# A change to a kernel

A Trainium2 kernel in Tile. Each change is traced through the code before it is run; then its result is given, and at the end why.

## The inputs

From the reference program:

~~~python
D_MODEL = 2048
BATCH = 1
SEQ = 256
DEPTH = 1
GLA_HEADS = 4
GLA_DK = D_MODEL // 8
GLA_DV = D_MODEL // 4
GLA_KEY_W = GLA_HEADS * GLA_DK
GLA_VAL_W = GLA_HEADS * GLA_DV
GLA_GATE_RANK = 16
GLA_GATE_TAU = 16.0
GLA_CHUNK = 64
CONV_CH = D_MODEL
CONV_WIDTH = 31
FFN_HIDDEN = (8 * D_MODEL + 3 * 256 - 1) // (3 * 256) * 256
RMS_EPS = 1e-6
LN_EPS = 1e-5
IN_SPLITS = (GLA_KEY_W, GLA_KEY_W, GLA_VAL_W, GLA_VAL_W, GLA_GATE_RANK, 2 * CONV_CH, 2 * D_MODEL)
IN_W = sum(IN_SPLITS)
kernel_name = 'hybrid_gla_conformer_conv_gated_merge'
_drawn_inputs = setup_inputs
def setup_inputs(seed: int = 0) -> dict:
    key = jax.random.key(seed)
    ks = jax.random.split(key, 19)
    L = DEPTH
    def nrm(k, shape, scale):
        return jax.random.normal(k, shape, jnp.float32) * scale
    return {
        'x': nrm(ks[0], (BATCH, SEQ, D_MODEL), 1.0),
        'norm_mix': 1.0 + nrm(ks[1], (L, D_MODEL), 0.02),
        'w_in': nrm(ks[2], (L, D_MODEL, IN_W), D_MODEL ** -0.5),
        'w_alpha2': nrm(ks[3], (L, GLA_GATE_RANK, GLA_KEY_W), GLA_GATE_RANK ** -0.5),
        'b_alpha2': nrm(ks[4], (L, GLA_KEY_W), 0.02),
        'gla_norm': 1.0 + nrm(ks[5], (L, GLA_VAL_W), 0.02),
        'w_o_gla': nrm(ks[6], (L, GLA_VAL_W, D_MODEL), GLA_VAL_W ** -0.5),
        'conv_w': nrm(ks[7], (L, CONV_WIDTH, CONV_CH), CONV_WIDTH ** -0.5),
        'conv_b': nrm(ks[8], (L, CONV_CH), 0.02),
        'conv_norm_g': 1.0 + nrm(ks[9], (L, CONV_CH), 0.02),
        'conv_norm_b': nrm(ks[10], (L, CONV_CH), 0.02),
        'w_pw2': nrm(ks[11], (L, CONV_CH, D_MODEL), CONV_CH ** -0.5),
        'b_pw2': nrm(ks[12], (L, D_MODEL), 0.02),
        'w_out': nrm(ks[13], (L, D_MODEL, D_MODEL), D_MODEL ** -0.5),
        'norm_ffn': 1.0 + nrm(ks[14], (L, D_MODEL), 0.02),
        'w_gate': nrm(ks[15], (L, D_MODEL, FFN_HIDDEN), D_MODEL ** -0.5),
        'w_up': nrm(ks[16], (L, D_MODEL, FFN_HIDDEN), D_MODEL ** -0.5),
        'w_down': nrm(ks[17], (L, FFN_HIDDEN, D_MODEL), FFN_HIDDEN ** -0.5),
        'norm_final': 1.0 + nrm(ks[18], (D_MODEL,), 0.02),
    }
def setup_inputs(seed=0):
    import zlib
    import numpy as np
    out = dict(_drawn_inputs(seed))
    spreads = {}
    factors = {'norm_mix': 3.376,
     'b_alpha2': 8.0,
     'gla_norm': 8.0,
     'conv_b': 16.455,
     'conv_norm_g': 56.408,
     'conv_norm_b': 62.876,
     'b_pw2': 42.136,
     'norm_ffn': 11.474,
     'norm_final': 8.073}
    for name, (base, spread) in spreads.items():
        noise = np.random.default_rng([zlib.crc32(name.encode()), seed]).standard_normal(out[name].shape)
        drawn = base * np.exp(spread * noise) if base else spread * noise
        out[name] = __import__('jax').numpy.asarray(drawn.astype(out[name].dtype))
    for name, factor in factors.items():
        out[name] = (out[name] * factor).astype(out[name].dtype)
    return out
~~~

## The kernel

This version passes the check below.

~~~python
from contextlib import ExitStack, nullcontext
from collections import deque
import concourse.bass as bass
from concourse import mybir
from concourse.masks import make_identity
from concourse._compat import with_exitstack
F32 = mybir.dt.float32
F32R = mybir.dt.float32r
AF = mybir.ActivationFunctionType
ALU = mybir.AluOpType
P = 128
T = 256
D = 2048
KT = D // P
HID = 5632
HT = HID // P
CW = 31
H = 4
NB = 512
Q0, K0, V0, R0, A0, U0, G0, GA0, GB0 = 0, 1024, 2048, 4096, 6144, 6160, 8208, 10256, 12304
P_MIX, P_CB, P_LG, P_LB, P_PB, P_GN, P_NF, P_BA = [i * 16 for i in range(8)]
LOOK = 4
RAW = 3
NA = 44
NPERS = 16
NF = 38
NX = 6
SEVEN = (3, 7)
NS = 8
WARM = 10
BUD, BG, BO = 1.22, 0.95, 1.05
@with_exitstack
def trunk(ctx: ExitStack, tc, xT, par, convw, ws, wal2, nfin, out):
    nc = tc.nc
    cpool = ctx.enter_context(tc.tile_pool(name="cpool", bufs=1))
    pers = ctx.enter_context(tc.tile_pool(name="pers", bufs=NPERS))
    wpool = ctx.enter_context(tc.tile_pool(name="wpool", bufs=LOOK + 1))
    dpool = ctx.enter_context(tc.tile_pool(name="dpool", bufs=1, space=bass.MemoryType.DRAM))
    mx = ExitStack()
    apool = mx.enter_context(tc.tile_pool(name="apool", bufs=NA, reuse_waits="tile"))
    tpool = mx.enter_context(tc.tile_pool(name="tpool", bufs=8, reuse_waits="tile"))
    ffn = {}
    pacc = ctx.enter_context(tc.tile_pool(name="pacc", bufs=8, space=bass.MemoryType.PSUM))
    uid = [0]
    def nm(s):
        uid[0] += 1
        return f"{s}_{uid[0]}"
    def atile(shape, dt=F32, s="a"):
        if ffn:
            return ffn["f"].tile(shape, dt, tag="f", name=nm(s))
        return apool.tile(shape, dt, tag="a", name=nm(s))
    def ttile(s="t"):
        if ffn:
            return atile([P, T], F32, s)
        return tpool.tile([P, T], F32, tag="t", name=nm(s))
    def ptile(dt=F32, s="p"):
        return pers.tile([P, NB], dt, tag="p", name=nm(s))
    def misc(shape=(P, 512)):
        return pacc.tile(list(shape), F32, tag="acc", name=nm("m"))
    v, sc, pe = nc.vector, nc.scalar, nc.tensor
    pr = cpool.tile([P, 8 * 16], F32, tag="pr", name="pr")
    nc.scalar.dma_start(pr, par)
    ones = cpool.tile([P, P], F32, tag="ones", name="ones")
    v.memset(ones, 1.0 / D)
    onesh = cpool.tile([P, P], F32, tag="onesh", name="onesh")
    v.memset(onesh, 1.0 / 512)
    eps6 = cpool.tile([P, 1], F32, tag="eps6", name="eps6")
    v.memset(eps6, 1e-6)
    eps5 = cpool.tile([P, 1], F32, tag="eps5", name="eps5")
    v.memset(eps5, 1e-5)
    ident = cpool.tile([P, P], F32, tag="ident", name="ident")
    make_identity(nc, ident)
    warm = misc()
    for i in range(WARM):
        pe.matmul(warm[:, 0:P], lhsT=ones, rhs=ones, start=True, stop=True)
    cw = cpool.tile([P, KT, CW], F32, tag="cw", name="cw")
    wa = []
    alr = cpool.tile([16, T], F32, tag="alr", name="alr")
    rstd = cpool.tile([P, T], F32, tag="rstd", name="rstd")
    dummy = cpool.tile([P, 1], F32, tag="dummy", name="dummy")
    ss = cpool.tile([P, 2, 5], F32, tag="ss", name="ss")
    def pcol(off, i):
        return pr[:, off + i:off + i + 1]
    def split(dst, src):
        sc.copy(dst[:, 0:T], src)
        v.tensor_tensor(dst[:, T:2 * T], src, dst[:, 0:T].bitcast(F32), op=ALU.subtract)
    tick = [0]
    order = {}
    done = set()
    class Work:
        def __init__(self):
            self.steps, self.last = deque(), 0
        def add(self, cost, fn, delay=0):
            self.steps.append((cost, fn, delay))
        def mark(self, name):
            self.add(0.0, lambda: done.add(name))
        def ready(self):
            return self.steps and self.last + self.steps[0][2] <= tick[0]
        def step(self):
            cost, fn, _ = self.steps.popleft()
            with ExitStack() as es:
                for e in "vp":
                    if e in order:
                        es.enter_context(tc.issue_after(order[e]))
                fn()
            self.last = tick[0]
            return cost
        def drain(self, name):
            while name not in done:
                self.step()
    conv_w_, gla_w_ = Work(), Work()
    credit = [0.0]
    def pump(amount):
        tick[0] += 1
        credit[0] = min(credit[0] + amount, 3.0)
        while credit[0] > 0 and (gla_w_.ready() or conv_w_.ready()):
            q = gla_w_ if gla_w_.ready() else conv_w_
            credit[0] -= q.step()
    blocks = []
    def add_block(width, nk, form, xs, evac, before=None, budget=BUD):
        blocks.append(dict(width=width, nk=nk, form=form, xs=xs, evac=evac,
                           before=before, budget=budget))
    loads = []
    staged = {}
    nload = [0]
    raws = {}
    def load_next():
        i = nload[0]
        if i >= len(loads):
            half_ahead()
            return
        nload[0] += 1
        g, e, n, k, kp, width = loads[i]
        first = i < len(blocks[0]["chunks"])
        if 0 < i and first:
            x_load(k, kp)
        if first or e == 0:
            size = n if first else 2 * n
            raw = (atile([P, NB], s="raw") if kp == 1 else
                   wpool.tile([P, 4 * NB], F32, tag="raw", name=nm("raw"), bufs=RAW))
            with tc.issue_after(order["s"]) if "s" in order else nullcontext():
                d = nc.sync.dma_start(raw[:, 0:size], ws[g, :, e:e + size])
            raws["t"] = raw
            if i == 0:
                order["s"] = d.ins
        r0 = 0 if first else e
        r = raws["t"][:, r0:r0 + n]
        if i == 0:
            x_load(k, kp)
        hi, lo = (wpool.tile([P, kp, width], F32R, tag=t, name=nm(t)) for t in ("hi", "lo"))
        fl = lambda t: t.rearrange("p k n -> p (k n)")
        order["a"] = sc.copy(fl(hi), r).ins
        gs = [x_gain(j) for j in range(k, k + kp)] if first else []
        order["v"] = v.tensor_tensor(fl(lo), r, fl(hi).bitcast(F32), op=ALU.subtract).ins
        for x in gs:
            XU.append(atile([P, 2 * T], F32R, "xu"))
            with tc.issue_after(order["a"]), tc.issue_after(order["v"]):
                split(XU[-1], x)
        staged[i] = (hi, lo)
    def run_blocks():
        group = 0
        for b in blocks:
            b["first"] = len(loads)
            kp = 2 * NB // b["width"]
            b["chunks"] = [(k, kp) for k in range(0, b["nk"], kp)]
            if b is blocks[0]:
                b["chunks"] = [(k, 1) for k in range(NS)] + b["chunks"][NS // 2:]
            for k, kp in b["chunks"]:
                at = k * b["width"]
                loads.append((group + at // (4 * NB), at % (4 * NB), kp * b["width"], k, kp, b["width"]))
            group += b["nk"] * b["width"] // (4 * NB)
        for b in blocks:
            if b["before"]:
                b["before"]()
            nch = len(b["chunks"])
            nt = b["width"] // P if b["form"] != "A" else 2
            acc = {}
            def part(c, n):
                hi, lo = staged[b["first"] + c]
                if c == 0:
                    acc[n] = pacc.tile([P, NB], F32, tag="acc", name=nm("acc"))
                a = acc[n]
                k0, kp = b["chunks"][c]
                for kk in range(kp):
                    k = k0 + kk
                    st, en = k == 0, k == b["nk"] - 1
                    x = b["xs"]()[k]
                    if b["form"] == "A":
                        xh, xl = x[n] if isinstance(x, list) else (
                            x[:, i * T + n * P:i * T + (n + 1) * P] for i in range(2))
                        pe.matmul(a, lhsT=xh, rhs=hi[:, kk, :], start=st, stop=False)
                        pe.matmul(a, lhsT=xh, rhs=lo[:, kk, :], start=False, stop=False)
                        last = pe.matmul(a, lhsT=xl, rhs=hi[:, kk, :], start=False, stop=en)
                    else:
                        xh, xl = x[:, 0:T], x[:, T:2 * T]
                        wh = hi[:, kk, n * P:(n + 1) * P]
                        wl = lo[:, kk, n * P:(n + 1) * P]
                        if b["form"] == "M":
                            pe.matmul(a, lhsT=wh, rhs=x, start=st, stop=False)
                            last = pe.matmul(a[:, T:2 * T], lhsT=wl, rhs=xh, start=False, stop=en)
                        else:
                            a1 = a[:, 0:T]
                            pe.matmul(a1, lhsT=wh, rhs=xh, start=st, stop=False)
                            pe.matmul(a1, lhsT=wh, rhs=xl, start=False, stop=False)
                            last = pe.matmul(a1, lhsT=wl, rhs=xh, start=False, stop=en)
                order["p"] = last.ins
                if c == nch - 1:
                    b["evac"](n, acc.pop(n))
            for c in range(nch):
                while nload[0] + halves[0] <= b["first"] + c + LOOK:
                    load_next()
                for n in range(nt):
                    part(c, n)
                del staged[b["first"] + c]
                pump(b["budget"])
    def merged_sum(a, bias=None):
        t1 = ttile("ms")
        if bias is None:
            sc.copy(t1, a[:, 0:T])
        else:
            sc.activation(t1, a[:, 0:T], AF.Identity, bias=bias)
        t2 = ttile("mt")
        v.tensor_tensor(t2, a[:, T:2 * T], t1, op=ALU.add)
        return t2
    def rms_bcast(dst, acc_t, mat, eps):
        m = misc()
        pe.matmul(m[:, 0:T], lhsT=mat, rhs=acc_t, start=True, stop=True)
        s = ttile("rs")
        sc.activation(s, m[:, 0:T], AF.Sqrt, bias=eps)
        v.reciprocal(dst, s)
    xp = []
    XU = []
    X = []
    ssum = []
    def x_load(k0, kp):
        if k0 % 2 == 0:
            xp.append(atile([P, 2, T], s="x"))
        with tc.issue_after(order["s"]):
            d = nc.sync.dma_start(xp[-1][:, k0 % 2:k0 % 2 + kp, :], xT[:, k0:k0 + kp, :])
        order["s"] = d.ins
    def x_gain(k):
        g = ttile("xg")
        v.tensor_scalar(g, xp[k // 2][:, k % 2, :], pcol(P_MIX, k), None, op0=ALU.mult)
        return g
    def x_sq(i):
        def f():
            q = atile([P, 2, T], s="sq")
            sc.activation(q, xp[i], AF.Square)
            if ssum:
                o = atile([P, 2, T], s="ssum")
                v.tensor_tensor(o, ssum[-1], q, op=ALU.add)
                ssum.append(o)
            else:
                ssum.append(q)
        return f
    def x_fold():
        f = ttile("sf")
        v.tensor_tensor(f, ssum[-1][:, 0, :], ssum[-1][:, 1, :], op=ALU.add)
        ssum.append(f)
    def x_norm():
        for i in range(8):
            conv_w_.add(0.6, x_sq(i))
        conv_w_.add(0.4, x_fold)
        conv_w_.add(1.7, lambda: rms_bcast(rstd, ssum[-1], ones, eps6), 1)
        conv_w_.mark("rstd")
        with tc.issue_after(order["s"]):
            nc.sync.dma_start(cw, convw)
        for i in range(2):
            wa.append(atile([16, NB], s="wa"))
            nc.sync.dma_start(wa[i], wal2[:, i * NB:(i + 1) * NB])
        for k in range(KT):
            conv_w_.add(0.7, x_scaled(k))
        conv_w_.mark("x")
    def x_scaled(k):
        def f():
            s = ptile(F32R, "xs")
            t = ttile("xn")
            v.scalar_tensor_tensor(t, in0=xp[k // 2][:, k % 2, :], scalar=pcol(P_MIX, k), in1=rstd,
                                   op0=ALU.mult, op1=ALU.mult)
            split(s, t)
            X.append(s)
        return f
    U = {}
    YC = {}
    US = {}
    def u_tile(i):
        if i // 2 not in U:
            U[i // 2] = atile([P, 2, T], s="u")
        return U[i // 2][:, i % 2, :]
    NU = 2
    def val_evac(blk):
        def f(n, a):
            u = u_tile(4 * blk + n)
            sc.copy(u, a[:, 0:T])
            v.tensor_tensor(u, a[:, T:2 * T], u, op=ALU.add)
        return f
    def gate_evac(blk):
        def f(n, a):
            i = 4 * blk + n
            if blk == 0 and n == 0:
                conv_w_.drain("rstd")
            t = merged_sum(a)
            s = ttile("sg")
            if blk < NU:
                v.tensor_tensor(s, t, rstd, op=ALU.mult)
                sc.activation(s, s, AF.Sigmoid)
                v.tensor_tensor(s, s, rstd, op=ALU.mult)
            else:
                sc.activation(s, t, AF.Sigmoid)
            v.tensor_tensor(u_tile(i), u_tile(i), s, op=ALU.mult)
            if n % 2:
                conv(i // 2)
        return f
    def conv(p):
        def first(j):
            def f():
                if j == 0:
                    YC[p] = atile([P, 2, T], s="yc")
                i = 2 * p + j
                sc.activation(YC[p][:, j, :], u_tile(i), AF.Identity,
                              scale=cw[:, i, CW - 1:CW], bias=pcol(P_CB, i))
            return f
        def tap(d, j):
            def f():
                i = 2 * p + j
                y = YC[p][:, j, :]
                v.scalar_tensor_tensor(y[:, d:T], in0=u_tile(i)[:, 0:T - d],
                                       scalar=cw[:, i, CW - 1 - d:CW - d], in1=y[:, d:T],
                                       op0=ALU.mult, op1=ALU.add)
            return f
        conv_w_.add(0.0, first(0))
        conv_w_.add(0.0, first(1))
        for d in range(1, CW):
            for j in range(2):
                conv_w_.add(0.37, tap(d, j))
    def layernorm():
        tmp = {}
        mu = cpool.tile([P, T], F32, tag="mu", name="mu")
        rs = cpool.tile([P, T], F32, tag="lnrs", name="lnrs")
        def addup(src, i):
            def f():
                if i == 0:
                    return
                o = atile([P, 2, T], s="ls")
                v.tensor_tensor(o, tmp["s"] if i > 1 else src(0), src(i), op=ALU.add)
                tmp["s"] = o
            return f
        def fold():
            o = ttile("lf")
            v.tensor_tensor(o, tmp["s"][:, 0, :], tmp["s"][:, 1, :], op=ALU.add)
            tmp["f"] = o
        for i in range(8):
            conv_w_.add(0.6, addup(lambda j: YC[j], i))
        conv_w_.add(0.35, fold)
        def mean():
            m = misc()
            pe.matmul(m[:, 0:T], lhsT=ones, rhs=tmp["f"], start=True, stop=True)
            sc.copy(mu, m[:, 0:T])
        conv_w_.add(0, mean, 2)
        def center(i):
            def f():
                v.tensor_tensor(YC[i], YC[i], mu.unsqueeze(1).broadcast_to([P, 2, T]), op=ALU.subtract)
                q = atile([P, 2, T], s="lq")
                sc.activation(q, YC[i], AF.Square)
                tmp[i] = q
            return f
        for i in range(8):
            conv_w_.add(0.6, center(i))
            conv_w_.add(0.6, addup(lambda j: tmp[j], i))
        conv_w_.add(0.35, fold)
        conv_w_.add(1.7, lambda: rms_bcast(rs, tmp["f"], ones, eps5), 2)
        def scale(i):
            def f():
                v.tensor_tensor(YC[i], YC[i], rs.unsqueeze(1).broadcast_to([P, 2, T]), op=ALU.mult)
                for j in range(2):
                    t = 2 * i + j
                    s = ttile("us")
                    sc.activation(s, YC[i][:, j, :], AF.Silu, scale=pcol(P_LG, t), bias=pcol(P_LB, t))
                    US[t] = atile([P, 2 * T], F32R, "us")
                    split(US[t], s)
            return f
        for i in range(8):
            conv_w_.add(1.3, scale(i))
        conv_w_.mark("conv")
    QK = {}
    VT = {}
    SR = {}
    OG = {}
    def qk_evac(which, blk):
        def f_(n, a):
            h, j = (4 * blk + n) // 2, n % 2
            if j == 0:
                QK[which, h] = atile([P, 2, T], s=which)
            d = QK[which, h][:, j, :]
            f = 1.0 / 16 if which == "q" else 1.0
            sc.activation(d, a[:, 0:T], AF.Copy, scale=f)
            v.scalar_tensor_tensor(d, in0=a[:, T:2 * T], scalar=f, in1=d, op0=ALU.mult, op1=ALU.add)
        return f_
    def v_evac(h):
        def f(n, a):
            VT[h, n] = atile([P, NB], s="v")
            sc.copy(VT[h, n], a)
        return f
    def alr_evac(n, a):
        sc.copy(alr, a[0:16, 0:T])
    def pair_evac(store, fn, s, after=None):
        def mk(blk):
            def f(n, a):
                i = 4 * blk + n
                if i % 2 == 0:
                    store[i // 2] = atile([P, 2, T], s=s)
                sc.activation(store[i // 2][:, i % 2, :], merged_sum(a), fn)
                if after and n == 3:
                    after(blk)
            return f
        return mk
    ST = [dict() for _ in range(H)]
    def c4(t):
        return t.rearrange("p j (c s) -> p (j c) s", s=64)
    def gla_att(h):
        st = ST[h]
        def z():
            m = misc()
            st["m"] = m
            for j in range(2):
                i = 2 * h + j
                pe.matmul(m[:, j * T:(j + 1) * T], lhsT=wa[i // 4][:, i % 4 * P:(i % 4 + 1) * P],
                          rhs=alr, start=True, stop=True)
        def decay():
            mn = atile([P, 2, T], s="mn")
            ab = atile([P, 2, T], s="ab")
            m = st.pop("m")
            for j in range(2):
                i = 2 * h + j
                mj = m[:, j * T:(j + 1) * T]
                sc.activation(ab[:, j, :], mj, AF.Abs, bias=pcol(P_BA, i))
                v.tensor_scalar(mn[:, j, :], mj, pcol(P_BA, i), 0.0, op0=ALU.add, op1=ALU.min)
            sc.activation(ab, ab, AF.Exp, scale=-1.0)
            sc.activation(ab, ab, AF.Ln, bias=1.0)
            st.update(b=mn, ab=ab)
        def decay2():
            v.tensor_tensor(st["b"], st["b"], st.pop("ab"), op=ALU.subtract)
        def cum(d):
            def f():
                o = atile([P, 2, T], s="cs")
                a_, o_ = c4(st["b"]), c4(o)
                sc.copy(o_[:, :, 0:d], a_[:, :, 0:d])
                v.tensor_tensor(o_[:, :, d:64], a_[:, :, d:64], a_[:, :, 0:64 - d], op=ALU.add)
                st["b"] = o
            return f
        def keys():
            b = st.pop("b")
            eb = atile([P, 2, T], s="eb")
            sc.activation(eb, b, AF.Exp, scale=1.0 / 16)
            en = atile([P, 2, 2, 64], s="en")
            odd = b.rearrange("p j (c h s) -> p j c h s", h=2, s=64)[:, :, :, 1, :]
            for j in range(2):
                sc.activation(en[:, j], odd[:, j], AF.Exp, scale=-1.0 / 16)
            df = atile([P, 2, T], s="df")
            v.tensor_tensor(c4(df), c4(b)[:, :, 63:64].broadcast_to([P, 8, 64]), c4(b), op=ALU.subtract)
            st.update(eb=eb, en=en, df=df)
        def keys2():
            df = st.pop("df")
            dk = atile([P, 2, T], s="dk")
            sc.activation(dk, df, AF.Exp, scale=1.0 / 16)
            dq = atile([P, 2, 2, 64], s="dq")
            even = df.rearrange("p j (c h s) -> p j c h s", h=2, s=64)[:, :, :, 0, :]
            for j in range(2):
                sc.activation(dq[:, j], even[:, j], AF.Exp, scale=-1.0 / 16)
            st.update(dk=dk, dq=dq, qs=[], ks=[])
        def queries(j):
            def f():
                eb, q = (t[:, j, :].rearrange("p (c s) -> p c s", s=64) for t in (st["eb"], QK["q", h]))
                dq = st["dq"][:, j]
                a = atile([P, 6, 64], s="qs")
                v.tensor_tensor(a[:, 0:4:2, :], q[:, 0::2, :], dq, op=ALU.mult)
                v.tensor_tensor(a[:, 1:4:2, :], q[:, 1::2, :], eb[:, 1::2, :], op=ALU.mult)
                v.tensor_tensor(a[:, 4, :], q[:, 2, :], eb[:, 2, :], op=ALU.mult)
                v.tensor_scalar(a[:, 5, :], a[:, 3, :], eb[:, 2, 63:64], None, op0=ALU.mult)
                st["qs"].append(a)
            return f
        def prods(j):
            def f():
                eb, dk, k = (t[:, j, :].rearrange("p (c s) -> p c s", s=64)
                             for t in (st["eb"], st["dk"], QK["k", h]))
                en = st["en"][:, j]
                a = atile([P, 6, 64], s="ks")
                v.tensor_tensor(a[:, 0::4, :], k[:, 0::2, :], dk[:, 0::2, :], op=ALU.mult)
                v.tensor_tensor(a[:, 1::4, :], k[:, 1::2, :], en, op=ALU.mult)
                v.tensor_tensor(a[:, 3, :], k[:, 1, :], dk[:, 1, :], op=ALU.mult)
                v.tensor_scalar(a[:, 2, :], a[:, 0, :], eb[:, 1, 63:64], None, op0=ALU.mult)
                st["ks"].append(a)
            return f
        def att():
            m = misc()
            qs, ks = st.pop("qs"), st.pop("ks")
            for c, ko, qo in ((0, 0, 0), (1, 4, 2), (2, 2, 4)):
                for j in range(2):
                    pe.matmul(m[:, c * P:(c + 1) * P], lhsT=ks[j][:, ko:ko + 2, :],
                              rhs=qs[j][:, qo:qo + 2, :], start=j == 0, stop=j == 1)
            raw = atile([P, 3 * P], s="at")
            sc.copy(raw, m[:, 0:3 * P])
            two = raw[:, 0:2 * P].rearrange("p (a b) -> p a b", a=2)
            nc.gpsimd.affine_select(out=two, in_=two, pattern=[[0, 2], [1, P]], compare_op=ALU.is_ge,
                                    fill=0.0, base=0, channel_multiplier=-1)
            st["at"] = raw
            for x in ("eb", "en", "dk", "dq"):
                st.pop(x)
        gla_w_.add(0.0, z, 1)
        gla_w_.add(0.7, decay, 1)
        gla_w_.add(0.6, decay2, 1)
        for d in (1, 2, 4, 8, 16, 32):
            gla_w_.add(0.6, cum(d), 1)
        gla_w_.add(0.6, keys, 1)
        gla_w_.add(0.0, keys2, 1)
        gla_w_.add(0.7, queries(0), 1)
        gla_w_.add(0.7, queries(1), 1)
        gla_w_.add(0.7, prods(0), 1)
        gla_w_.add(0.7, prods(1), 1)
        gla_w_.add(0.0, att, 2)
    def gla_out(h):
        st = ST[h]
        def outp(pp):
            def f():
                at = st["at"]
                m = misc()
                for q in range(2):
                    e = 2 * pp + q
                    es = slice(e * P, (e + 1) * P)
                    o = m[:, q * T:(q + 1) * T]
                    pe.matmul(o[:, 0:P], lhsT=VT[h, 0][:, es], rhs=at[:, 0:P], start=True, stop=True)
                    pe.matmul(o[:, P:T], lhsT=VT[h, 0][:, es], rhs=at[:, 2 * P:3 * P], start=True, stop=False)
                    pe.matmul(o[:, P:T], lhsT=VT[h, 1][:, es], rhs=at[:, P:2 * P], start=False, stop=True)
                t = atile([P, 2, T], s="o")
                sc.copy(t.rearrange("p a b -> p (a b)"), m)
                q_ = atile([P, 2, T], s="oq")
                sc.activation(q_, t, AF.Square)
                st["o", pp], st["q", pp] = t, q_
            return f
        def add():
            s2 = atile([P, 2, T], s="os")
            v.tensor_tensor(s2, st.pop(("q", 0)), st.pop(("q", 1)), op=ALU.add)
            s1 = ttile("of")
            v.tensor_tensor(s1, s2[:, 0, :], s2[:, 1, :], op=ALU.add)
            st["s1"] = s1
        def norm():
            r = atile([P, T], s="orr")
            rms_bcast(r, st.pop("s1"), onesh, eps6)
            st["r"] = r
        gla_w_.add(0.0, outp(0), 2)
        gla_w_.add(0.0, outp(1), 1)
        gla_w_.add(1.0, add, 1)
        gla_w_.add(1.7, norm, 1)
    def gla_gate(h):
        st = ST[h]
        def gate(e):
            def f():
                i = 4 * h + e
                t = ttile("og")
                v.scalar_tensor_tensor(t, in0=st["o", e // 2][:, e % 2, :], scalar=pcol(P_GN, i),
                                       in1=SR[i // 2][:, i % 2, :], op0=ALU.mult, op1=ALU.mult)
                t2 = ttile("og2")
                v.tensor_tensor(t2, t, st["r"], op=ALU.mult)
                OG[i] = atile([P, 2 * T], F32R, "ogs")
                split(OG[i], t2)
            return f
        for e in range(4):
            gla_w_.add(1.0, gate(e), 1)
        gla_w_.mark(("gla", h))
    SGA, SGB = {}, {}
    MG = {}
    XR = {}
    H2 = {}
    Y2 = []
    HS = {}
    GT = {}
    HTK = {}
    sums = {}
    def o_evac(blk):
        def f(n, a):
            i = 4 * blk + n
            t = merged_sum(a)
            g = SGA[i // 2][:, i % 2, :]
            v.tensor_tensor(g, t, g, op=ALU.mult)
        return f
    def pw_evac(blk):
        def f(n, a):
            i = 4 * blk + n
            t = merged_sum(a, pcol(P_PB, i))
            u = ttile("mg")
            v.tensor_tensor(u, t, SGB[i // 2][:, i % 2, :], op=ALU.mult)
            w = ttile("mg2")
            v.tensor_tensor(w, u, SGA[i // 2][:, i % 2, :], op=ALU.add)
            MG[i] = ptile(F32R, "mgs")
            split(MG[i], w)
        return f
    def out_before(blk):
        def f():
            if blk == 0:
                mx.close()
                es = ctx.enter_context
                ffn["f"] = es(tc.tile_pool(name="fpool", bufs=NF, reuse_waits="tile"))
                ffn["x"] = es(tc.tile_pool(name="xpool", bufs=NX, reuse_waits="tile"))
            for i in range(2 * blk, 2 * blk + 2):
                XR[i] = atile([P, 2, T], s="xr")
                nc.sync.dma_start(XR[i], xT[:, 2 * i:2 * i + 2, :])
        return f
    def out_evac(blk):
        def f(n, a):
            i = 4 * blk + n
            t = merged_sum(a)
            if i % 2 == 0:
                H2[i // 2] = atile([P, 2, T], s="h2")
            h = H2[i // 2][:, i % 2, :]
            v.tensor_tensor(h, t, XR[i // 2][:, i % 2, :], op=ALU.add)
            if i % 2 == 0:
                YP[i // 2] = atile([P, 2, T], s="yp")
            y = YP[i // 2][:, i % 2, :]
            v.tensor_scalar(y, h, pcol(P_NF, i), None, op0=ALU.mult)
            s = atile([P, 2 * T], F32R, "y2s")
            split(s, y)
            Y2.append(s)
            if i % 2 == 1:
                token_sums(i // 2, YP.pop(i // 2))
                q = atile([P, 2, T], s="hq")
                sc.activation(q, H2[i // 2], AF.Square)
                if i > 1:
                    o = atile([P, 2, T], s="hss")
                    v.tensor_tensor(o, sums["h"], q, op=ALU.add)
                    q = o
                sums["h"] = q
            if i == 15:
                fo = ttile("hf")
                v.tensor_tensor(fo, sums["h"][:, 0, :], sums["h"][:, 1, :], op=ALU.add)
                sums["f"] = fo
        return f
    r2 = cpool.tile([P, 2], F32, tag="r2", name="r2")
    H0, H1 = slice(0, P), slice(P, T)
    YP, SY, DY = {}, {}, {}
    HSV, HSD = {}, {}
    kp = tc.keep_in_program_order
    def token_sums(p, y):
        if p in SEVEN:
            f = atile([P, 4, P], s="sf")
            v.tensor_tensor(f[:, 0], y[:, 0, H1], y[:, 1, H1], op=ALU.subtract)
            v.tensor_tensor(f[:, 1], f[:, 0], y[:, 0, H0], op=ALU.subtract)
            v.tensor_tensor(f[:, 2], y[:, 0, H0], y[:, 0, H1], op=ALU.subtract)
            v.tensor_tensor(f[:, 3], y[:, 1, H0], f[:, 1], op=ALU.add)
            SY[p] = [atile([P, 4, P], F32R, "sy") for _ in range(2)]
            hi, lo = SY[p]
        else:
            f = atile([P, 2, P], s="df")
            v.tensor_tensor(f, y[:, :, H0], y[:, :, H1], op=ALU.subtract)
            DY[p] = atile([P, 2, 2, P], F32R, "dy")
            hi, lo = DY[p][:, 0], DY[p][:, 1]
        sc.copy(hi, f)
        v.tensor_tensor(lo, f, hi.bitcast(F32), op=ALU.subtract)
    gu = [("gu", b, p, "S" if p in SEVEN else "P") for b in range(11) for p in range(8)]
    HORDER = [9, 10] + list(range(9))
    dn = [("dn", q, p, "D") for q in range(2) for p in range(22)]
    steps = gu + dn
    halves = [0]
    prepared = {}
    g0 = [0]
    vt = dict(d=0.0, p=0.0)
    def wsrc(i):
        what, b, p, _ = steps[i]
        if what == "gu":
            return [(g0[0] + 8 * b + 4 * n + p // 2, p % 2 * 2 * NB) for n in range(2)]
        k2 = 2 * HORDER[p // 2] + p % 2
        return [(g0[0] + 88 + 11 * (2 * b + n) + k2 // 2, k2 % 2 * 2 * NB) for n in range(2)]
    def wt(tag):
        return wpool.tile([P, 2, NB], F32R, tag=tag, name=nm(tag))
    def xt(s, dt=F32R):
        return ffn["x"].tile([P, 2, NB], dt, tag="x", name=nm(s))
    def cast(dst, src):
        kp(sc.copy(dst, src))
    def sub(dst, src, hi):
        kp(v.tensor_tensor(dst, src, hi.bitcast(F32), op=ALU.subtract))
    def step_ops(i):
        kind = steps[i][3]
        w = prepared[i] = {}
        def load():
            raw = w["raw"] = wpool.tile([P, 2, 2, NB], F32, tag="raw", name=nm("raw"), bufs=RAW)
            for n, (g, at) in enumerate(wsrc(i)):
                kp(nc.sync.dma_start(raw[:, n], ws[g, :, at:at + 2 * NB].rearrange("p (k n) -> p k n", k=2)))
        def hi_of(key, src, tile):
            def f():
                w[key] = [tile("hi"), None]
                cast(w[key][0], src())
            return f
        def lo_of(key, src, tile):
            def f():
                hi = w[key][0]
                w[key][1] = tile("lo")
                sub(w[key][1], src(), hi)
            return f
        r = lambda n: lambda: w["raw"][:, n]
        if kind != "S":
            return [(0, "s", 0, load)] + [op for h in range(2) for op in
                                          ((h, "a", 0, hi_of(h, r(h), wt)), (h, "d", 1.224, lo_of(h, r(h), wt)))]
        def t13():
            raw = w["raw"]
            t = w["t"] = xt("t13", F32)
            fl = raw.rearrange("p a k n -> p (a k) n")
            kp(v.tensor_tensor(t, fl[:, 0::3], raw[:, 1, 0:1].broadcast_to([P, 2, NB]), op=ALU.add))
        def t2():
            raw = w["raw"]
            kp(v.tensor_tensor(raw[:, 1, 0], w["t"][:, 1], raw[:, 0, 0], op=ALU.add))
        def t4():
            raw = w["raw"]
            kp(v.tensor_tensor(w["t"][:, 0], raw[:, 1, 0], raw[:, 0, 1], op=ALU.add))
        def hi4():
            t = w["t4"] = xt("t4")
            cast(t[:, 0], w["t"][:, 0])
        def lo4():
            sub(w["t4"][:, 1], w["t"][:, 0], w["t4"][:, 0])
            del w["t"]
        tt = lambda: w["t"]
        return [(0, "s", 0, load), (0, "a", 0, hi_of(0, r(0), wt)), (0, "d", 1.224, t13),
                (0, "a", 0, hi_of("t13", tt, xt)), (0, "d", 1.224, lo_of(0, r(0), wt)), (0, "d", 0.684, t2),
                (1, "a", 0, hi_of(1, r(1), wt)), (1, "d", 1.224, lo_of("t13", tt, xt)), (1, "d", 0.684, t4),
                (1, "a", 0, hi4), (1, "d", 1.224, lo_of(1, r(1), wt)), (1, "d", 0.684, lo4)]
    todo = deque()
    listed = [0]
    def fill():
        if len(todo) < 8 and listed[0] < len(steps):
            i = listed[0]
            listed[0] += 1
            todo.extend((2 * i + h, e, c, f) for h, e, c, f in step_ops(i))
    def next_prep(upto):
        fill()
        if not todo or todo[0][0] > upto:
            return False
        vector = False
        while todo and todo[0][0] <= upto and not (vector and todo[0][1] == "d"):
            _, e, cost, f = todo.popleft()
            f()
            vt["d"] += cost
            vector = vector or e == "d"
            fill()
        return True
    def half_ahead():
        while next_prep(halves[0]):
            pass
        halves[0] += 1
    def y_op(k, t):
        return [Y2[k][:, i * T + t * P:i * T + (t + 1) * P] for i in range(2)]
    def products(i):
        what, b, p, kind = steps[i]
        w = prepared[i]
        half = lambda key, j: [t[:, j] for t in w[key]]
        if what == "dn":
            hb = HORDER[p // 2]
            out = []
            for t in range(2):
                for n in range(2):
                    prs = []
                    for j in range(2):
                        jj = slice((p % 2 * 2 + j) * P, (p % 2 * 2 + j + 1) * P)
                        prs.append(([x[:, jj] for x in HSV[hb, t]], half(n, j)))
                    out.append(((t, n), prs))
            return out
        k0, k1 = 2 * p, 2 * p + 1
        if kind == "P":
            dd = [[DY[p][:, i, j] for i in range(2)] for j in range(2)]
            return [(2, [(y_op(k0 + j, 0), half(0, j)) for j in range(2)]),
                    (4, [(y_op(k0 + j, 1), half(0, j)) for j in range(2)]),
                    (5, [(y_op(k0 + j, 1), half(1, j)) for j in range(2)]),
                    (3, [(dd[j], half(1, j)) for j in range(2)])]
        s = [[t[:, j] for t in SY[p]] for j in range(4)]
        t4 = [w["t4"][:, 0], w["t4"][:, 1]]
        return [(1, [(y_op(k0, 0), half(0, 0))]),
                (6, [(s[1], half(1, 0))]),
                (7, [(s[2], half("t13", 1))]),
                (2, [(y_op(k1, 0), half(0, 1))]),
                (4, [(y_op(k1, 1), t4)]),
                (5, [(s[0], half("t13", 0))]),
                (3, [(s[3], half(1, 1))])]
    evac = deque()
    turns = deque()
    def pump_d():
        while vt["d"] < vt["p"]:
            if evac and evac[0][0] <= vt["d"]:
                _, cost, f = evac.popleft()
                vt["d"] += cost
                f()
            elif next_prep(2 * cur[0] + 4):
                pass
            elif evac and evac[0][0] <= vt["p"]:
                vt["d"] = max(vt["d"], evac[0][0])
            else:
                vt["d"] = vt["p"]
    cur = [0]
    def turn(ready, f):
        turns.append((ready, 0.45, f))
    def later(cost, f, wait=0.0):
        evac.append((vt["p"] + wait, cost, f))
    def gu_evac(blk):
        e = {}
        def new(key):
            e[key] = atile([P, NB], s=key)
            return e[key]
        tt = lambda dst, x, y, op=ALU.add: kp(v.tensor_tensor(dst, x, y, op=op))
        def silu(t, n):
            kp(sc.activation(t, t, AF.Silu, scale=r2[:, n:n + 1]))
        def b1(a):
            kp(sc.copy(new("s"), a))
        def b6(a):
            tt(new("u2"), a, e["s"])
        def b7(a):
            tt(new("u3"), a, e["u2"])
        def b2(a):
            tt(e["s"], a, e["s"])
            silu(e["s"], 0)
        def b4(a):
            tt(new("g"), a, e["u3"])
            silu(e["g"], 1)
        def b5(a):
            tt(e["u3"], a, e["u3"], ALU.subtract)
            tt(e["u2"], a, e["u2"], ALU.subtract)
        def gated(key, g, n):
            x = e[key]
            kp(v.scalar_tensor_tensor(x, in0=x, scalar=r2[:, n:n + 1], in1=e[g], op0=ALU.mult, op1=ALU.mult))
            back(blk, n, x)
        def b3(a):
            tt(e["u2"], a, e["u2"])
        def done_bank(b, a):
            if b == 1:
                b1(a)
            elif b == 5:
                later(1.4, lambda: b5(a))
            elif b == 3:
                later(0.7, lambda: b3(a))
                later(0.7, lambda: gated("u3", "g", 1))
                later(0.7, lambda: gated("u2", "s", 0))
            else:
                later(0.7, lambda: {6: b6, 7: b7, 2: b2, 4: b4}[b](a))
        return done_bank
    def back(blk, n, x):
        st = {}
        def t():
            m = misc()
            for j in range(4):
                kp(pe.transpose(m[:, j * P:(j + 1) * P], x[:, j * P:(j + 1) * P], ident))
            later(0.7, lambda: cut(m), 0.2)
        def cut(m):
            hi, lo = HSV[blk, n] = ptile(F32R, "hsh"), ptile(F32R, "hsl")
            cast(hi, m)
            sub(lo, m, hi)
            if blk not in HORDER[:2]:
                d = HSD[blk, n] = dpool.tile([2, P, NB], F32, tag=f"hs{blk}{n}", name=nm("hsd"))
                for z, q in enumerate((hi, lo)):
                    nc.gpsimd.dma_start(d[z], q.bitcast(F32))
        turn(vt["p"] + 4.0, t)
    def reload(blk):
        for n in range(2):
            if blk == 8:
                h = xt("hr")
                hi, lo = h[:, 0], h[:, 1]
            else:
                hi, lo = (atile([P, NB], F32R, "hr") for _ in range(2))
            for z, q in enumerate((hi, lo)):
                kp(nc.sync.dma_start(q.bitcast(F32), HSD[blk, n][z]))
            HSV[blk, n] = (hi, lo)
    def h2_norm():
        m = misc()
        for h in range(2):
            kp(pe.matmul(m[:, h:h + 1], lhsT=sums["f"][:, h * P:(h + 1) * P], rhs=ones[:, 0:1],
                         start=True, stop=True))
        s = cpool.tile([P, 2], F32, tag="r2s", name="r2s")
        kp(sc.activation(s, m[:, 0:2], AF.Sqrt, bias=eps6))
        later(0.2, lambda: kp(v.reciprocal(r2, s)), 0.5)
    def h2_turn(th, nb):
        def f():
            m = misc()
            for q in range(4):
                i = 4 * nb + q
                kp(pe.transpose(m[:, q * P:(q + 1) * P], H2[i // 2][:, i % 2, th * P:(th + 1) * P], ident))
            HTK[th, nb] = ptile(s="htk")
            kp(sc.copy(HTK[th, nb], m))
        return f
    NFT = {}
    def dn_evac(q):
        def add(t, nb, a, p0=0, p1=NB, c=None):
            h = HTK[t, nb]
            kp(v.tensor_tensor(h[:, p0:p1], a[:, p0:p1], h[:, p0:p1], op=ALU.add))
            sq = atile([P, NB], s="dq")
            c = nb if c is None else c
            kp(sc.activation(sq[:, p0:p1], h[:, p0:p1], AF.Square, accum_out=ss[:, t, c:c + 1]))
        def scaled(t, nb):
            h = HTK[t, nb]
            kp(v.tensor_tensor(h, h, NFT[nb], op=ALU.mult))
        def final(t, a):
            add(t, 3, a, 0, 256, 3)
            add(t, 3, a, 256, 512, 4)
            s1 = cpool.tile([P, 1], F32, tag=f"s1{t}", name=nm("s1"))
            kp(v.reduce_sum(s1, ss[:, t, :], axis=mybir.AxisListType.X))
            s2 = cpool.tile([P, 1], F32, tag=f"s2{t}", name=nm("s2"))
            kp(sc.activation(s2, s1, AF.Sqrt, scale=1.0 / D, bias=eps6))
            s3 = cpool.tile([P, 1], F32, tag=f"s3{t}", name=nm("s3"))
            kp(v.reciprocal(s3, s2))
            for m in (0, 1, 3, 2):
                o = atile([P, NB], s="fin")
                if m % 3:
                    kp(sc.mul(o, HTK[t, m], s3))
                elif m == 3:
                    kp(v.scalar_tensor_tensor(o, in0=HTK[t, 3], scalar=s3, in1=NFT[3], op0=ALU.mult,
                                              op1=ALU.mult))
                else:
                    kp(v.tensor_scalar(o, HTK[t, m], s3, None, op0=ALU.mult))
                kp(nc.sync.dma_start(out[t * P:(t + 1) * P, m * NB:(m + 1) * NB], o))
        def done_bank(b, a):
            t, n = b
            nb = 2 * q + n
            if nb == 3:
                later(1.5, lambda: final(t, a))
            else:
                later(0.7, lambda: add(t, nb, a))
                later(0.7, lambda: scaled(t, nb))
        return done_bank
    def run_ffn():
        for r, (f, c) in enumerate([(h2_norm, 0.25)] + [(h2_turn(th, nb), 0.45) for th in range(2) for nb in range(4)]):
            turns.append((14.0 + 2.5 * r, c, f))
        uses = {}
        for i, (what, b, p, kind) in enumerate(steps):
            for bank in ({"S": (1, 6, 7, 2, 4, 5, 3), "P": (2, 4, 5, 3)}.get(kind) or
                         [(t, n) for t in range(2) for n in range(2)]):
                uses.setdefault((what, b, bank), []).append(i)
        acc, evacs = {}, {}
        i = 0
        while i < len(steps):
            now = [i, i + 1] if i == len(steps) - 2 else [i]
            cur[0] = i
            while next_prep(2 * now[-1] + 1):
                pass
            what, b, p, kind = steps[i]
            if what == "dn" and b == 0:
                if p == 0:
                    for z in range(2):
                        nf = xt("nf", F32)
                        for y in range(2):
                            NFT[2 * z + y] = nf[:, y]
                            kp(nc.sync.dma_start(nf[:, y], nfin[(2 * z + y) * NB:(2 * z + y + 1) * NB]
                                                 .partition_broadcast(P)))
                    Y2.clear(), SY.clear(), DY.clear()
                if p < 9:
                    reload(HORDER[2 + p])
            if what == "dn" and (b, p) == (1, 4):
                kp(sc.activation(dummy, eps6, AF.Sqrt))
            if (what, b) not in evacs:
                evacs[what, b] = (gu_evac if what == "gu" else dn_evac)(b)
            groups = [products(j) for j in now]
            for z in range(len(groups[0])):
                while turns and turns[0][0] <= vt["p"]:
                    _, cost, f = turns.popleft()
                    vt["p"] += cost
                    f()
                for j, g in zip(now, groups):
                    bank, prs = g[z]
                    u = uses[what, b, bank]
                    if j == u[0]:
                        acc[bank] = misc()
                    a = acc[bank]
                    for q, ((xh, xl), (wh, wl)) in enumerate(prs):
                        st, en = j == u[0] and q == 0, j == u[-1] and q == len(prs) - 1
                        kp(pe.matmul(a, lhsT=xh, rhs=wh, start=st, stop=False))
                        kp(pe.matmul(a, lhsT=xh, rhs=wl, start=False, stop=False))
                        kp(pe.matmul(a, lhsT=xl, rhs=wh, start=False, stop=en))
                        vt["p"] += 0.682
                    if j == u[-1]:
                        evacs[what, b](bank, acc.pop(bank))
                pump_d()
            for j in now:
                del prepared[j]
            i += len(now)
        while evac:
            evac.popleft()[2]()
    xu = lambda: XU
    xx = lambda: X
    def b_scaled():
        conv_w_.drain("x")
        xp.clear()
        XU.clear()
        ssum.clear()
    for blk in range(4):
        src = xu if blk < NU else xx
        add_block(NB, KT, "M", src, val_evac(blk),
                  before=b_scaled if blk == NU else None, budget=0.0 if blk == 0 else BG)
        add_block(NB, KT, "M", src, gate_evac(blk),
                  before=x_norm if blk == 0 else None, budget=BG)
    add_block(P, KT, "S", xx, alr_evac)
    for blk in range(2):
        add_block(NB, KT, "M", xx, qk_evac("k", blk))
    for blk in range(2):
        add_block(NB, KT, "M", xx, qk_evac("q", blk))
    def att_all():
        for h in range(H):
            gla_att(h)
    for h in range(4):
        add_block(NB, KT, "A", xx, v_evac(h), before=att_all if h == 0 else None)
    rk = pair_evac(SR, AF.Silu, "sr", after=lambda h: (gla_out(h), gla_gate(h)))
    for blk in range(4):
        add_block(NB, KT, "M", xx, rk(blk))
    ga = pair_evac(SGA, AF.Sigmoid, "sga")
    for blk in range(4):
        add_block(NB, KT, "M", xx, ga(blk), before=layernorm if blk == 0 else None)
    gb = pair_evac(SGB, AF.Sigmoid, "sgb")
    for blk in range(4):
        add_block(NB, KT, "M", xx, gb(blk))
    for blk in range(4):
        add_block(NB, KT, "M", lambda: OG, o_evac(blk),
                  before=(lambda: gla_w_.drain(("gla", 3))) if blk == 0 else None, budget=BO)
    for blk in range(4):
        add_block(NB, KT, "M", lambda: US, pw_evac(blk),
                  before=(lambda: conv_w_.drain("conv")) if blk == 0 else None)
    for blk in range(4):
        add_block(NB, KT, "M", lambda: MG, out_evac(blk), before=out_before(blk))
    g0[0] = sum(b["nk"] * b["width"] for b in blocks) // (4 * NB)
    run_blocks()
    run_ffn()
def kernel(**inputs):
    import numpy as _np
    import concourse.bacc as _bacc
    import concourse.tile as _tile
    from concourse import mybir as _mybir
    from concourse.bass_utils import run_bass_kernel_spmd as _run
    a = {k: _np.asarray(w) for k, w in inputs.items()}
    cols = lambda w: w.reshape(-1, P).T
    par = _np.concatenate([cols(a[n][0]) for n in (
        "norm_mix", "conv_b", "conv_norm_g", "conv_norm_b", "b_pw2", "gla_norm", "norm_ffn", "b_alpha2")]
        + [cols(a["b_alpha2"][0])], axis=1)
    def pack(name, cols, width=NB):
        w = a[name][0]
        for c in cols:
            k = 4 * NB // width
            b = w[:, c:c + width].reshape(-1, k, P, width).transpose(0, 2, 1, 3)
            packed.append(b.reshape(-1, P, 4 * NB))
    def span(c, n):
        return range(c, c + n, NB)
    packed = []
    for c in range(0, D, NB):
        pack("w_in", (U0 + c, G0 + c))
    pack("w_in", (A0,), P)
    for c, n in ((K0, 1024), (Q0, 1024), (V0, D), (R0, D), (GA0, D), (GB0, D)):
        pack("w_in", span(c, n))
    for name in ("w_o_gla", "w_pw2", "w_out"):
        pack(name, span(0, D))
    for c in range(0, HID, NB):
        pack("w_gate", (c,))
        pack("w_up", (c,))
    pack("w_down", span(0, D))
    feeds = {
        "xT": a["x"][0].T.reshape(KT, P, T).transpose(1, 0, 2),
        "par": par,
        "convw": a["conv_w"][0].T.reshape(KT, P, CW).transpose(1, 0, 2),
        "weights": _np.concatenate(packed),
        "w_alpha2": a["w_alpha2"][0],
        "norm_final": a["norm_final"],
    }
    nc = _bacc.Bacc("TRN2", target_bir_lowering=False, num_devices=1)
    arrays, args = {}, []
    for name, w in feeds.items():
        w = _np.ascontiguousarray(w)
        arrays[f"in_{name}_dram"] = w
        args.append(nc.dram_tensor(f"in_{name}_dram", w.shape, _mybir.dt.from_np(w.dtype),
                                   kind="ExternalInput").ap())
    args.append(nc.dram_tensor("out_0_dram", (T, D), _mybir.dt.float32, kind="ExternalOutput").ap())
    with _tile.TileContext(nc) as tc:
        trunk(tc, *args)
    r = _run(nc, [arrays], core_ids=[0])
    return r.results[0]["out_0_dram"].reshape(1, T, D)
~~~

## The check

Each version is built for the chip and then run in the instruction-level simulator with its race detector on. The run must end, and the outputs must be finite and agree with the reference within bounds. A version can fail by a data race, a semaphore race, a deadlock, NaN or inf, wrong values, a read of memory that it has not written, or a refusal by the build. The simulator fills memory that was never written with NaN and refuses most reads of bytes that still belong to an earlier tile. Tile gives a tile its slot at its first write; tiles of one tag take their slots in the order in which the code first writes them, while other ready work may be reordered; a deadlock over slots is found when the kernel is built.

## Change 1, to the kernel above

~~~diff
--- before.py
+++ after.py
@@ -25,7 +25,7 @@
 NPERS = 16
 NF = 38
 NX = 6
-SEVEN = (3, 7)
+SEVEN = ((2, 7), (2, 4, 7))
 NS = 8
 WARM = 10
 BUD, BG, BO = 1.22, 0.95, 1.05
@@ -640,22 +640,25 @@
     HSV, HSD = {}, {}
     kp = tc.keep_in_program_order
     def token_sums(p, y):
-        if p in SEVEN:
+        kinds = [p in z for z in SEVEN]
+        parts = []
+        if any(kinds):
             f = atile([P, 4, P], s="sf")
             v.tensor_tensor(f[:, 0], y[:, 0, H1], y[:, 1, H1], op=ALU.subtract)
             v.tensor_tensor(f[:, 1], f[:, 0], y[:, 0, H0], op=ALU.subtract)
             v.tensor_tensor(f[:, 2], y[:, 0, H0], y[:, 0, H1], op=ALU.subtract)
             v.tensor_tensor(f[:, 3], y[:, 1, H0], f[:, 1], op=ALU.add)
             SY[p] = [atile([P, 4, P], F32R, "sy") for _ in range(2)]
-            hi, lo = SY[p]
-        else:
+            parts.append((f, *SY[p]))
+        if not all(kinds):
             f = atile([P, 2, P], s="df")
             v.tensor_tensor(f, y[:, :, H0], y[:, :, H1], op=ALU.subtract)
             DY[p] = atile([P, 2, 2, P], F32R, "dy")
-            hi, lo = DY[p][:, 0], DY[p][:, 1]
-        sc.copy(hi, f)
-        v.tensor_tensor(lo, f, hi.bitcast(F32), op=ALU.subtract)
-    gu = [("gu", b, p, "S" if p in SEVEN else "P") for b in range(11) for p in range(8)]
+            parts.append((f, DY[p][:, 0], DY[p][:, 1]))
+        for f, hi, lo in parts:
+            sc.copy(hi, f)
+            v.tensor_tensor(lo, f, hi.bitcast(F32), op=ALU.subtract)
+    gu = [("gu", b, p, "S" if p in SEVEN[b % 2] else "P") for b in range(11) for p in range(8)]
     HORDER = [9, 10] + list(range(9))
     dn = [("dn", q, p, "D") for q in range(2) for p in range(22)]
     steps = gu + dn
@@ -785,13 +788,14 @@
                 _, cost, f = evac.popleft()
                 vt["d"] += cost
                 f()
-            elif next_prep(2 * cur[0] + 4):
+            elif next_prep(2 * cur[0] + 4 + freed[0]):
                 pass
             elif evac and evac[0][0] <= vt["p"]:
                 vt["d"] = max(vt["d"], evac[0][0])
             else:
                 vt["d"] = vt["p"]
     cur = [0]
+    freed = [0]
     def turn(ready, f):
         turns.append((ready, 0.45, f))
     def later(cost, f, wait=0.0):
@@ -827,7 +831,7 @@
             tt(e["u2"], a, e["u2"])
         def done_bank(b, a):
             if b == 1:
-                b1(a)
+                later(0.0, lambda: b1(a))
             elif b == 5:
                 later(1.4, lambda: b5(a))
             elif b == 3:
@@ -951,7 +955,10 @@
             if (what, b) not in evacs:
                 evacs[what, b] = (gu_evac if what == "gu" else dn_evac)(b)
             groups = [products(j) for j in now]
+            freed[0] = 0
             for z in range(len(groups[0])):
+                if kind != "D":
+                    freed[0] = int(z >= (4 if kind == "S" else 2))
                 while turns and turns[0][0] <= vt["p"]:
                     _, cost, f = turns.popleft()
                     vt["p"] += cost
~~~

### Trace

1. The diff, in order.
   - `SEVEN` becomes a pair of sets indexed by `b % 2`: even blocks use the "S" form at p = 2 and 7, odd blocks at p = 2, 4 and 7.
   - `token_sums` may now build `SY[p]`, `DY[p]` or both. These are tiles of tag "f" in `fpool`, bufs `NF = 38`.
   - `gu` picks its kind by block parity, which alters the order of PSUM banks 1, 6, 7 and the x-tiles of tag "x" (`NX = 6`).
   - `pump_d` may prepare up to `2 * cur[0] + 4 + freed[0]`, touching wpool tags "hi" and "lo" (5 slots), "raw" (3) and tag "x".
   - `freed` is a new list, set before use in `run_ffn`.
   - Bank 1's copy `b1` moves into the `evac` queue.
   - `freed[0]` is cleared per step and set to 1 from z = 4 (S) or z = 2 (P). It stays 0 for kind "D".

2. Which tiles does `token_sums` create now? `kinds` is [T,T] for p = 2 and 7, [F,T] for p = 4, and [F,F] otherwise. `any(kinds)` holds at 2, 4, 7, so SY has 3 entries of 2 tiles, which is 6 tiles. `not all(kinds)` holds at 0, 1, 3, 4, 5, 6, so DY has 6 tiles. Before the change, `SEVEN = (3, 7)` gave SY 4 and DY 6. Growth is 2 tiles. Each is P x 512 x 4 bytes, one 2 KiB slot of tag "f". The pool's byte size does not change, since `NF` stays 38, so the question is whether 38 slots suffice.

3. Are the operands complete? An S step in `products` reads `SY[p]` at 2, 7 (all blocks) and 4 (odd blocks). A P step reads `DY[p]` at 0, 1, 3, 5, 6 and, in even blocks, 4. Every one exists. At p = 4 the loop `for f, hi, lo in parts` pairs each f with its own hi and lo, although the name `f` is rebound; the tuple holds the right one. The names close.

4. Which "f" tiles live past the out projection? `Y2` is 16 tiles, read by `y_op` through gate/up block 10. `H2` is 8 tiles, read by the transposes in `h2_turn`. SY is 6 and DY is 6, read through blocks 9 and 10. Sum: 16 + 8 + 6 + 6 = 36. The old code had 34.

5. Trip i = 1 of `out_evac`: few tiles live, no pressure. A middle trip, i = 9 (p = 4): Y2 10, H2 5, SY[2] 2, DY[0,1,3] 3 make 20. With YP, `sums["h"]`, XR of blocks 2 and 3 (at most 4), two f tiles, SY[4] 2 and DY[4] 1 this is about 31, under 38.

6. Last trip, i = 15 (p = 7), first part. Before `token_sums`: Y2 16, H2 8, SY[2], SY[4] 4, DY 6 = 34, plus YP[7] and `sums["h"]` = 36. Then "sf" makes 37. The four ops fill f, after which YP[7] has no later reader ("y2s" was split earlier), giving 36. The two "sy" tiles make 38. That fits exactly: 34 + sums + sf + 2 = 38. The subtract into lo then ends "sf", leaving 37.

7. Last trip, second part:
   - `q = atile([P, 2, T], s="hq")` with `sc.activation(q, H2[i // 2], AF.Square)` takes slot 38.
   - `o = atile([P, 2, T], s="hss")` with `v.tensor_tensor(o, sums["h"], q, op=ALU.add)` needs a further slot at its first write, while both inputs are still live.

   The demand is 36 + sums + hq + hss = 39 against 38. The old code had 34 + 3 = 37, so it passed with one slot to spare.

8. Can one of the 36 be given back before that add? Y2, SY and DY have readers in `run_ffn` up to the last gate/up blocks. H2 is the earliest to go, through `kp(pe.transpose(... H2[i // 2] ...))`. Those turns stand behind `h2_norm`: `turns` lists `(h2_norm, 0.25)` first at 14.0 and the `h2_turn` entries from 16.5. All use `kp`, the keep-in-program-order wrapper, on the tensor engine. `h2_norm` has a matmul with `lhsT=sums["f"]`, and `sums["f"]` is made from the "hss" tile. So H2's release waits for the transposes, these wait for the `h2_norm` matmul, that waits for `sums["f"]`, and that waits for the add which needs the slot. The cycle closes. XR[7] ended with the add into `h`, and the "ms"/"mt" tiles with theirs; neither is in the count.

9. Could another tag absorb the tile? `atile` always draws from `ffn["f"]` with tag "f" once `ffn` is set, and `out_before(0)` set it. `xpool` serves only `xt`. No relief there.

10. The deferred `b1`: the queue is FIFO, bank 1 finishes at z = 0 of p = 7 and banks 6 and 7 later, so `new("s")` precedes `b6` reading `e["s"]`. Its PSUM slot is needed again only at p = 2 of the next block. Sound.

11. `freed`: half 1 of step cur+2 takes a sixth "hi"/"lo" tile, so it needs half 0 of step cur read out. In P, `half(0, j)` is read at z = 0 and 1, before z = 2. In S it is read at z = 0 and 3, before z = 4. Both matmul sets are traced first, so this closes. For x-tiles in an odd block, cur = 2 holds hi, lo, t4 and step 4 adds t, hi, lo, t4: seven against `NX = 6`. From z = 4 on cur's t4 has been read by bank 4, which leaves six.

12. Weighing: the shortage in step 7 does not depend on timing, since 36 tiles have later readers and three more must coexist. It is met before any gate/up work. No wrong value or race is found ahead of it. The forecast is a slot deadlock over tag "f", found at the build, at the "hss" tile of i = 15.

Verdict before the run: it deadlocks (chance of passing: 4 in 100).

### Result

The version deadlocked.

~~~text
DeadlockException: Deadlock detected!
Tile raw_1757_9522 (needed by I-9523, InstDMACopy from kernel.py::689) is waiting for a slot of tag 'raw' of pool 'wpool' (bufs=3); all of that tag's slots are held by raw_1734_9418, raw_1745_9472, raw_1751_9490.
Tile hss_1728_9386 (needed by I-9387, InstTensorTensor from kernel.py::629) is waiting for a slot of tag 'f' of pool 'fpool' (bufs=38); all of that tag's slots are held by dy_1560_8625, dy_1571_8660, dy_1622_8898, dy_1663_9102, dy_1675_9141, dy_1713_9340, h2_1553_8603, h2_1564_8638, h2_1602_8835, h2_1615_8876, h2_1653_9073, h2_1668_9119, h2_1706_9318, h2_1718_9355, hq_1727_9384, hss_1715_9345, sy_1609_8860, sy_1610_8861, sy_1660_9098, sy_1661_9099, sy_1725_9380, sy_1726_9381, y2s_1555_8607, y2s_1558_8620, y2s_1566_8642, y2s_1569_8655, y2s_1604_8839, y2s_1607_8852, y2s_1617_8880, y2s_1620_8893, [cut]
If the tiles on a line above must be live at the same time, raise bufs= for their tag or give some of them another tag.
  line 1076, in kernel: with _tile.TileContext(nc) as tc:
~~~

## Trying a fix

Step 7 found it: `hss_1728` is the 39th tile of tag 'f' (`bufs=38`), with `hq_1727` and `hss_1715` as live inputs beside the 36 of step 4. `raw_1757` is likely only held up behind it. The holder list is cut. A repair must spare one slot there; writing the sum over `hq` does.

~~~diff
--- before.py
+++ after.py
@@ -626,7 +626,5 @@
                 sc.activation(q, H2[i // 2], AF.Square)
                 if i > 1:
-                    o = atile([P, 2, T], s="hss")
-                    v.tensor_tensor(o, sums["h"], q, op=ALU.add)
-                    q = o
+                    v.tensor_tensor(q, sums["h"], q, op=ALU.add)
                 sums["h"] = q
             if i == 15:
~~~

At i = 15 the peak becomes 36 + old sum + `hq` = 38. The add ends the old sum, so `hf` takes slot 38 and `h2_norm` can run. The add overwrites its own input element for element, as `val_evac` does. Gate/up tiles of tag 'f' start at p = 7, after the `h2_turn` entries have freed `H2`. The main risk is a second slot fault in tags 'x', 'hi' or 'acc', hidden so far. Chance of passing: 83 in 100.

The patched version passed the check.

The pass bears out the count: with the sum written over `hq`, the tiles of tag 'f' fit in 38 slots and no second slot fault shows in 'x', 'hi' or 'acc'. It was not run on a chip. The patch cures the fault for the check and keeps the whole change, but leaves no spare slot at i = 15. Raising `NF` to 39 is another place to mend, untested here. What held up raw_1757 stays a guess.

## Why change 1 failed

The rule that decides the case is that a tile needs a slot at its first write, so the inputs of a running sum and an output that has a tile of its own must be live together. It comes from the check's text and the message. Before the change SY covered two pairs only, which left one slot of `NF` spare at the last add.

On a chip. The build stops while the instructions are being ordered, so no program exists and nothing reaches a chip.

The trace in hindsight. The forecast was right, and step 7 decided it. Step 8 gives the cycle correctly. Step 5 counts XR of block 3, but `out_before(3)` creates those tiles only after block 2, so its 31 is too high by at least two; the conclusion stands. Step 12 is false where it says the shortage is met "before any gate/up work": `half_ahead` prepares the first gate/up steps during the last out-projection block.

Step 10 is false where it says the PSUM slot "is needed again only at p = 2 of the next block". All banks share tag "acc" with 8 slots. Seven accumulators are live as p = 7 begins, so at p = 0 of the next block bank 2 can take the eighth and bank 4 needs a released one.

The deferred `b1` and `freed` remain in the patched version, which passed; no run tested either alone.

To carry over. When a change adds long-lived tiles to a shared tag, count at the fullest point the tiles with later readers plus the temporaries that must be live beside them, such as the inputs and any separate output of a running sum. Then ask whether any release depends on the tile that waits.
